# A change to a kernel

A Trainium2 kernel in Tile. Each change is traced through the code before it is run; then its result is given, and at the end why.

## The inputs

From the reference program:

~~~python
D_MODEL = 1024
BATCH = 1
SEQ = 512
DEPTH = 1
DEC_BATCH = 8
DEC_SEQ = 8
PAST_LEN = 2048
PAGE_SIZE = 128
D_CONV = D_MODEL
CONV_WIDTH = 3
HEAD_DIM = 64
N_HEADS = D_MODEL // HEAD_DIM
N_KV_HEADS = 4
GROUP = N_HEADS // N_KV_HEADS
WINDOW = 128
BLOCK = WINDOW
D_FF = 2816
Q_WIDTH = N_HEADS * HEAD_DIM
KV_WIDTH = N_KV_HEADS * HEAD_DIM
IN_WIDTH = 3 * D_CONV + Q_WIDTH + 2 * KV_WIDTH + 2 * D_MODEL
RMS_EPS = 1e-6
NEG_INF = -1e30
kernel_name = 'hybrid_conv_swa_sink_convffn_adaln_step'
_drawn_inputs = setup_inputs
def setup_inputs(seed: int = 0) -> dict:
    key = jax.random.key(seed)
    ks = jax.random.split(key, 24)
    f32 = jnp.float32
    def nrm(k, shape, scale=1.0):
        return jax.random.normal(k, shape, f32) * scale
    buf_len = min(WINDOW, PAST_LEN)
    return {
        'x_prompt': nrm(ks[0], (BATCH, SEQ, D_MODEL)),
        'x_sample': nrm(ks[1], (DEC_BATCH, DEC_SEQ, D_MODEL)),
        'c_prompt': nrm(ks[2], (BATCH, D_MODEL)),
        'c_sample': nrm(ks[3], (DEC_BATCH, D_MODEL)),
        'state_conv': nrm(ks[4], (DEPTH, DEC_BATCH, CONV_WIDTH - 1, D_CONV)),
        'cache_k_win': nrm(ks[5], (DEPTH, DEC_BATCH, buf_len, N_KV_HEADS, HEAD_DIM)),
        'cache_v_win': nrm(ks[6], (DEPTH, DEC_BATCH, buf_len, N_KV_HEADS, HEAD_DIM)),
        'state_ffn_conv': nrm(ks[7], (DEPTH, DEC_BATCH, CONV_WIDTH - 1, D_FF)),
        'norm1_g': 1.0 + nrm(ks[8], (DEPTH, D_MODEL), 0.01),
        'norm2_g': 1.0 + nrm(ks[9], (DEPTH, D_MODEL), 0.01),
        'w_ada': nrm(ks[10], (DEPTH, D_MODEL, 6 * D_MODEL), 0.3 * D_MODEL ** -0.5),
        'b_ada': nrm(ks[11], (DEPTH, 6 * D_MODEL), 0.01),
        'w_in': nrm(ks[12], (DEPTH, D_MODEL, IN_WIDTH), D_MODEL ** -0.5),
        'conv_w': nrm(ks[13], (DEPTH, CONV_WIDTH, D_CONV), CONV_WIDTH ** -0.5),
        'w_conv_out': nrm(ks[14], (DEPTH, D_CONV, D_MODEL), D_CONV ** -0.5),
        'attn_sinks': nrm(ks[15], (DEPTH, N_HEADS)),
        'w_attn_out': nrm(ks[16], (DEPTH, Q_WIDTH, D_MODEL), Q_WIDTH ** -0.5),
        'w_mix_out': nrm(ks[17], (DEPTH, D_MODEL, D_MODEL), D_MODEL ** -0.5),
        'w_up': nrm(ks[18], (DEPTH, D_MODEL, 2 * D_FF), D_MODEL ** -0.5),
        'ffn_conv_w': nrm(ks[19], (DEPTH, CONV_WIDTH, D_FF), CONV_WIDTH ** -0.5),
        'w_down': nrm(ks[20], (DEPTH, D_FF, D_MODEL), D_FF ** -0.5),
        'final_g': 1.0 + nrm(ks[21], (D_MODEL,), 0.01),
    }
def setup_inputs(seed=0):
    import zlib
    import numpy as np
    out = dict(_drawn_inputs(seed))
    spreads = {}
    factors = {'norm1_g': 11.233,
     'norm2_g': 180.612,
     'b_ada': 2.934,
     'attn_sinks': 200.0,
     'final_g': 160.653,
     'state_conv': 8.0,
     'state_ffn_conv': 5.763,
     'w_attn_out': 6.271}
    for name, (base, spread) in spreads.items():
        noise = np.random.default_rng([zlib.crc32(name.encode()), seed]).standard_normal(out[name].shape)
        drawn = base * np.exp(spread * noise) if base else spread * noise
        out[name] = __import__('jax').numpy.asarray(drawn.astype(out[name].dtype))
    for name, factor in factors.items():
        out[name] = (out[name] * factor).astype(out[name].dtype)
    return out
~~~

## The kernel

This version passes the check below. Parts that the changes do not touch are left out, as marked.

~~~python
from contextlib import ExitStack
import numpy as np
import concourse.bass as bass
import concourse.tile as tile
from concourse import mybir
from concourse._compat import with_exitstack
from concourse.masks import make_identity
F32 = mybir.dt.float32
F32R = mybir.dt.float32r
AF = mybir.ActivationFunctionType
ALU = mybir.AluOpType
AX = mybir.AxisListType
P = 128
# ... lines 14 to 18 left out
GRP = [(0, 256), (256, 576)]
# ... lines 20 to 44 left out
    row = np.arange(P)
# ... lines 46 to 51 left out
        at = CNS + q * 2 * P
# ... lines 53 to 61 left out
def step_kernel(ctx: ExitStack, tc: tile.TileContext, ins: dict, outs: list):
    nc = tc.nc
    PSUM = bass.MemoryType.PSUM
# ... lines 65 to 80 left out
    def aux():
        return pa.tile([P, 512], F32, tag="aux", name=nm("aux"))
# ... lines 83 to 130 left out
    def split_w_moved(raw):
# ... lines 132 to 135 left out
        pool.dma_start(lo.bitcast(F32), raw, accum_op=ALU.add)
# ... lines 137 to 155 left out
    def kstep(dst, w, xs, k, groups=(0, 1)):
# ... lines 157 to 159 left out
        for wt, x, st, sp_ in ((hi(k), xh, first, False), (hi(k), xl, False, False), (lo(k), xh, False, last)):
            for g in groups:
                matmul(dst[g], wt, x[:, GRP[g][0] : GRP[g][1]], start=st, stop=sp_)
# ... lines 163 to 170 left out
    def product_g(w, xs, g, bank=None, between=None):
        a = aux() if bank is None else bank
        dst = a[:, : GRP[g][1] - GRP[g][0]]
        for k in range(len(xs)):
            kstep({g: dst}, w, xs, k, (g,))
            if between is not None and k == between[0]:
                between[1]()
        return dst
    class PairOperands:
# ... lines 180 to 183 left out
        def sums(self):
            if not self.r:
                self.r = slot("r0"), slot("r1")
                for r, (hi, lo) in zip(self.r, self.x):
                    dve.tensor_tensor(out=r, in0=hi.bitcast(F32), in1=lo.bitcast(F32), op=ALU.add)
# ... lines 189 to 192 left out
            dve.tensor_tensor(out=t[:, b], in0=r1[:, b], in1=t[:, a], op=ALU.add)
# ... lines 194 to 222 left out
    class BesideOperands:
        def __init__(self, x0, x1, r0, r1, made):
            self.x, self.r, self.made = (x0, x1), (r0, r1), made
        def sums(self):
# ... lines 227 to 229 left out
            dve.tensor_tensor(out=t[:, b], in0=r1[:, b], in1=t[:, a], op=ALU.add)
# ... lines 231 to 250 left out
    class RawOperands:
# ... lines 252 to 258 left out
        def sums(self):
# ... lines 260 to 263 left out
            dve.tensor_tensor(out=t[:, b], in0=r1[:, b], in1=t[:, a], op=ALU.add)
# ... lines 265 to 298 left out
    def pair_weights(ra, rb, moved=""):
        c0, c1 = slice(0, 4), slice(4, 8)
        w = {}
        def add(out, x, y):
            dve.tensor_tensor(out=out, in0=x, in1=y, op=ALU.add)
# ... lines 304 to 308 left out
        def low(name, src):
            hi, lo = w[name]
            if name in moved:
                act.activation(lo, hi.bitcast(F32), AF.Copy, scale=-1.0)
                pool.dma_start(lo.bitcast(F32), src, accum_op=ALU.add)
# ... lines 314 to 317 left out
        def sums1():
            w["raw"] = slot("s3", shape=[P, 4, P])
            add(w["raw"], ra[:, c0], rb[:, c0])
            add(rb[:, c0], rb[:, c0], rb[:, c1])
        def sums2():
            add(ra[:, c0], ra[:, c0], rb[:, c0])
            add(ra[:, c1], ra[:, c1], ra[:, c0])
# ... lines 325 to 339 left out
    def pair_product(w, x, steps, out_a0, out_a1, out_b0, out_b1):
        X, Z = (aux()[:, :HT] for _ in range(2))
        Y = halves(mmps())[1][:, :HT]
        p5 = slot("p5")[:, :HT]
        def part(bank, wn, xn_, more=True):
            (hi, lo), xs = w[wn], x[xn_]
            for k in range(4):
                xh, xl = xs[k]
                passes = (hi(k), xh), (hi(k), xl), (lo(k), xh)
                for n, (wt, xx) in enumerate(passes):
                    matmul(
                        bank, wt, xx, start=not more and k + n == 0, stop=k + n == 5,
                        skip_group_check=more,
# ... lines 353 to 356 left out
        parts = [
# ... lines 358 to 362 left out
            (Z, "s4", "x11", lambda: out_a1(Z, p5, ALU.add)),
# ... lines 364 to 367 left out
        for at, (bank, wn, xn_, after) in enumerate(parts):
# ... lines 369 to 375 left out
    def load(dst, src):
        return tc.keep_in_program_order(nc.sync.dma_start(dst, src))
# ... lines 378 to 441 left out
    xTt = [wp.tile([P, 4, NT], F32, tag="oh", name=nm("xT"), bufs=2) for _ in range(2)]
    xT = [xTt[k // 4][:, k % 4, :] for k in range(NK)]
    def rows_rsqrt(out, src, n=P):
        dve.tensor_scalar(
            out=out, in0=src, scalar1=1.0 / D, scalar2=EPS, op0=ALU.mult, op1=ALU.add
# ... lines 447 to 455 left out
    def turn_in(i, hh):
        n = P if i < 4 else 64
        a = aux()
# ... lines 459 to 468 left out
    def turn_c():
        a = aux()
# ... lines 471 to 473 left out
        a = aux()
        transpose(a[:, :88], par, ident[:88, :88])
        dve.tensor_copy(out=parT, in_=a[:, :88])
    def factors(i0, i1):
        r = rs[:, i0:i1]
        dve.tensor_tensor(out=r, in0=part[:, 0, i0:i1], in1=part[:, 1, i0:i1], op=ALU.add)
        rows_rsqrt(r, r)
    def spread(dst, r, rows):
        matmul(
            dst, r.to_broadcast([P, P]), ident[:, rows[0] : rows[1]], start=True, stop=True
        )
    def spread_group(r, g, rows=(64, P)):
        a = aux()
# ... lines 487 to 493 left out
    def affine(out, sc_blk, g_col, n):
        dve.scalar_tensor_tensor(
# ... lines 496 to 499 left out
            op0=ALU.add,
            op1=ALU.mult,
# ... lines 502 to 504 left out
    def ada1_step(j):
        if j not in ada1_ps:
            ada1_ps[j] = aux()
# ... lines 508 to 514 left out
        row = slot("row", shape=[P, 256])
        act.copy(row, ada1_ps[j][:, :256])
        return row
    def ada1_turn(j, row):
        a = aux()
# ... lines 520 to 525 left out
        dve.tensor_tensor(
            out=out, in0=src[:, 0], in1=bias.unsqueeze(3).to_broadcast([P, 2, 2, 9]), op=ALU.add
        )
        dve.tensor_tensor(out=out, in0=out, in1=src[:, 1], op=ALU.add)
        affine(A1[:, k, :], 8 + 2 * j, 48 + 2 * j, 2)
    def normed(k):
        xn.append(slot("xn"))
        dve.tensor_tensor(out=xn[k], in0=xT[k], in1=R, op=ALU.mult)
    def h_parts(k):
# ... lines 535 to 537 left out
        pool.tensor_tensor(out=d, in0=d, in1=bc(A[:, 1:9]), op=ALU.mult)
        pool.tensor_tensor(out=d, in0=d, in1=bc(B[:, 1:9]), op=ALU.add)
        act.activation(pv(hi), pv(t), AF.Identity, scale=A[:, 0:1], bias=B[:, 0:1])
        done = act.activation(sv(hi), sv(t), AF.Copy).ins
        dve.tensor_scalar(
            out=pv(t), in0=pv(t), scalar1=A[:, 0:1], scalar2=B[:, 0:1], op0=ALU.mult, op1=ALU.add
# ... lines 544 to 560 left out
    wk_parts = [
        [wp.tile([P, NK, P], F32R, tag=tag, name=nm(tag), bufs=S_BUFS) for tag in ("whi", "wlo")]
        for _ in range(3)
# ... lines 564 to 574 left out
    def keep_warm(bank, n):
        for _ in range(n):
# ... lines 577 to 591 left out
    warm = aux()
    normed(0)
    normed(1)
    row = ada1_step(0)
# ... lines 596 to 605 left out
    kps = [halves(mmps()) for _ in range(2)]
# ... lines 607 to 612 left out
    kps.append([aux()[:, :256], aux()[:, :320]])
    row = ada1_step(1)
# ... lines 615 to 626 left out
        row = ada1_step(c)
# ... lines 628 to 668 left out
    V = [slot("V", shape=[P, 2, 256]) for _ in range(3)]
# ... lines 670 to 672 left out
        at = i * P if i < 4 else NT - P
        return t[:, at : at + P]
    for i in range(5):
        ps = aux()
# ... lines 677 to 687 left out
    for i in (3, 4):
        a = aux()
# ... lines 690 to 697 left out
    HALF = (slice(0, 64), slice(64, 128))
    KS, QS, ready = {}, {}, {}
    qS = slot("qS", shape=[P, 2, 2, 4, 2, 2, 8])
    qX = slot("qX", shape=[P, 2, 2, 4, 2, 8])
    def key_parts(hd):
        mine, other = HALF[hd % 2], HALF[1 - hd % 2]
        kh, kl = slot("kh", F32R, [P, 512]), slot("kl", F32R, [P, 512])
        split(kh[mine], kl[mine], pv(kT[hd // 2])[mine])
        for x in (kh, kl):
            nc.gpsimd.dma_start(x[other].bitcast(F32), x[mine].bitcast(F32))
        KS[hd] = kh, kl
    def queries(t, ps=None):
# ... lines 710 to 713 left out
        hd, g2 = t // 2, t % 2
        qq = [slot("q", F32R, [P, 512]) for _ in range(2)]
        for par in range(2):
            nc.scalar.activation(qq[par][HALF[par]], pv(ps)[HALF[par]], AF.Copy, scale=scale)
        for par in range(2):
            q, mine, other = qq[par], HALF[par], HALF[1 - par]
            nc.vector.scalar_tensor_tensor(
                out=low[mine], in0=pv(ps)[mine], scalar=scale, in1=q[mine].bitcast(F32),
                op0=ALU.mult, op1=ALU.subtract,
            )
            nc.gpsimd.dma_start(q[other].bitcast(F32), low[mine].bitcast(F32))
            QS[4 * hd + 2 * g2 + par] = q
            ready[hd] = ticks[0] + Q_TICKS
            dst = qS[:, hd // 2, :, :, par, g2, :] if par == hd % 2 else qX[:, hd // 2, :, :, g2, :]
            nc.vector.tensor_scalar(
                out=dst[mine], in0=sv(ps)[mine].rearrange("p (q b t) -> p q b t", q=2, b=4),
                scalar1=scale, scalar2=None, op0=ALU.mult,
            )
        if g2 == 1:
            par = 1 - hd % 2
            for q in range(2):
                nc.gpsimd.dma_start(
                    qS[HALF[1 - par], hd // 2, q, :, par, :, :].rearrange("p b g t -> p b (g t)"),
                    qX[HALF[par], hd // 2, q].rearrange("p b g t -> p b (g t)"),
# ... lines 738 to 747 left out
    nd = con[:, 0:256]
# ... lines 749 to 754 left out
    nc.vector.tensor_scalar(out=nsnk, in0=snk, scalar1=-1.0, scalar2=None, op0=ALU.mult)
    snks = cp.tile([P, 4], F32, tag="snks", name="snks")
    sel = cp.tile([P, 4, 4], F32, tag="sel", name="sel")
    nc.vector.tensor_tensor(
# ... lines 759 to 761 left out
        op=ALU.mult,
# ... lines 763 to 765 left out
    nc.vector.tensor_scalar(out=nsnks, in0=snks, scalar1=-1.0, scalar2=None, op0=ALU.mult)
    par2 = cp.tile([74, P], F32, tag="par2", name="par2")
    for dst, src in (
        (par2[:66], ins["ffn_conv_w"].rearrange("o a (r c) -> (o a r) c", c=P)),
        (par2[66:], ins["final_g"].rearrange("(r c) -> r c", c=P)),
    ):
        with tc.issue_after(h_ready[0]):
            tc.keep_in_program_order(nc.gpsimd.dma_start(dst, src))
    par2T = cp.tile([P, 74], F32, tag="par2T", name="par2T")
    def state_in(parts, nm_, n):
        t = cp.tile([P, n, 16], F32, tag=nm_, name=nm_)
        ps = aux()
# ... lines 778 to 783 left out
    ot = [wp.tile([P, 4, NT], F32, tag="oh", name=nm("o"), bufs=2) for _ in range(2)]
    def softmax(s, n, sinks, nsinks, w):
# ... lines 786 to 798 left out
        nc.vector.tensor_tensor(out=es, in0=sinks, in1=nmx, op=ALU.add)
        nc.scalar.activation(es, es, AF.Exp)
        nc.vector.tensor_tensor(out=den, in0=den, in1=es, op=ALU.add)
        nc.vector.reciprocal(out=den, in_=den)
        for x in range(n):
            nc.vector.tensor_scalar(
                out=s[x // 2][:, x % 2, :w], in0=s[x // 2][:, x % 2, :w],
                scalar1=den[:, x : x + 1], scalar2=None, op0=ALU.mult,
# ... lines 807 to 816 left out
                caches[q].append(t)
    def decode_scores(q, s, cV):
        kTc = []
        for raw, v in (caches[q][:2], caches[q][2:]):
            cV.append(v)
            a = aux()
            for b in range(2):
                for j in range(2):
                    at = (b * 2 + j) * P
                    transpose(a[:, at : at + P], raw[:, b, j * P : j * P + P], ident)
            t = slot("kTc", shape=[P, 2, 2, P])
            nc.scalar.copy(t.rearrange("p b j w -> p (b j w)"), a)
            kTc.append(t)
            yield False
        s += [slot("s", shape=[P, 2, 256]) for _ in range(2)]
        S = [aux() for _ in range(2)]
        for j in range(2):
            at = j * 256
            lhs = qS[:, j, q].rearrange("p b x g t -> p (b x g t)")
            for b in range(4):
                for hf in range(2):
                    matmul(
                        S[hf][32 * b : 32 * b + 32, at : at + P],
                        lhs[HALF[hf], 32 * b : 32 * b + 32],
                        kTc[b // 2][HALF[hf], b % 2, j, :],
                        start=True, stop=True,
                    )
            for hf in range(2):
                matmul(
                    S[hf][:, at + P : at + 2 * P], lhs[HALF[hf]], tok_cols(kT[j][HALF[hf]], 4),
                    start=True, stop=True,
                )
            for hf in range(2):
                hd = 2 * j + hf
                nc.vector.scalar_tensor_tensor(
                    out=s[j][:, hf, :], in0=nds[:, q, :], scalar=slo[:, hd : hd + 1],
                    in1=S[hf][:, at : at + 256], op0=ALU.mult, op1=ALU.add,
                )
            yield False
        softmax(s, 4, snks, nsnks, 256)
        yield False
    def decode_values(q, s, cV):
        pt = []
        for kt in range(2):
            a = aux()
            for hd in range(4):
                transpose(
                    a[:, hd * P : hd * P + P], s[hd // 2][:, hd % 2, kt * P : kt * P + P], ident
                )
            t = slot("pt", shape=[P, 512])
            nc.scalar.copy(t, a)
            pt.append(t)
            yield False
        yield False
        c = slice(512 + 32 * q, 512 + 32 * q + 32)
        for j in range(2):
            O = aux()
            matmul(O, vt(4)[:, j * P : j * P + P], pt[1], start=True, stop=False)
            p4 = pt[0].rearrange("p (h b r) -> p h b r", h=4, b=4)
            o4 = O.rearrange("p (h b r) -> p h b r", h=4, b=4)
            for b in range(4):
                matmul(
                    o4[:, :, b, :], cV[b // 2][:, b % 2, j * P : j * P + P], p4[:, :, b, :],
                    start=False, stop=(b == 3),
                )
            oX = slot("oX", shape=[P, 2, 32])
            for hf in range(2):
                src = O[HALF[hf]].rearrange("p (h b x g t) -> p h x g b t", h=4, b=4, x=2, g=2)
                src = src[:, 2 * j + hf]
                dst = ot[j][:, 2 * hf : 2 * hf + 2, c]
                nc.scalar.copy(
                    dst[HALF[hf]].rearrange("p g (b t) -> p g b t", b=4), src[:, hf]
                )
                nc.scalar.copy(
                    oX[HALF[hf]].rearrange("p g (b t) -> p g b t", b=4), src[:, 1 - hf]
                )
                nc.sync.dma_start(dst[HALF[1 - hf]], oX[HALF[hf]])
            yield False
    def prompt_scores(hd, i):
        w = 256 if i else P
# ... lines 897 to 915 stand in the diff
        pts = []
        for kt in range(2 if i else 1):
            a = aux()
            for par in range(2):
                for x in range(2):
                    at = (2 * par + x) * P
                    transpose(
                        a[:, at : at + P], ss[x][:, par, kt * P : kt * P + P], ident
                    )
            t = slot("pt", shape=[P, 512])
            nc.scalar.copy(t, a)
            pts.append(t)
        return pts
    def prompt_values(hd, i, pts):
        nkt = len(pts)
        O = aux()
        for n in range(2 * nkt):
            kt, par = n // 2, n % 2
            done = nc.tensor.matmul(
                O[HALF[par], :256],
                vt(i - nkt + 1 + kt)[:, hd * 64 : hd * 64 + 64],
                pts[kt][:, par * 256 : par * 256 + 256],
                start=(kt == 0), stop=(kt == nkt - 1),
            )
            if n:
                tc.keep_in_program_order(done)
        nc.scalar.copy(
            ot[hd // 2][:, 2 * (hd % 2) : 2 * (hd % 2) + 2, i * P : i * P + P],
            O[:, :256].rearrange("p (g c) -> p g c", g=2),
        )
    def attention():
        units = [(hd, i) for hd in range(4) for i in range(4)]
        s, pts = {}, {}
        for n in range(len(units) + 3):
            if n in CACHE_AT:
                cache_load(CACHE_AT.index(n))
            if n < len(units):
                hd, i = units[n]
                while 4 * hd + 3 not in QS or ticks[0] < ready[hd]:
                    yield False
                s[n] = prompt_scores(hd, i)
            yield False
            if n >= 3:
                prompt_values(*units[n - 3], pts.pop(n - 3))
            if 2 <= n <= len(units) + 1:
                pts[n - 2] = prompt_turn(units[n - 2][1], s.pop(n - 2))
            yield False
        filler[1] = .35
        before = None
        for n in range(3):
            s, more = [], []
            if n < 2:
                yield from decode_scores(n, s, more)
            if before is not None:
                yield from before
            before = decode_values(n, s, more)
    sto = cp.tile([P, NF, 18], F32, tag="sto", name="sto")
    def padded():
        t = slot("pad", shape=[P, 594])
        nc.gpsimd.memset(t[:, 0:2], 0.0)
        return t
    def b10(t):
        return t[:, 514:594].rearrange("p (b e) -> p b e", b=8)
    def conv(u, w0, w1, w2, st):
        nc.gpsimd.tensor_copy(out=b10(u)[:, :, 0:2], in_=st.rearrange("p (b e) -> p b e", b=8))
        y = slot("y", shape=[P, 594])
        act.activation(y[:, :592], u[:, 0:592], AF.Copy, scale=w0)
        conv_taps(y, u, w1, w2)
        return y
    def conv_taps(y, u, w1, w2):
        for at, w in ((1, w1), (2, w2)):
            dve.scalar_tensor_tensor(
                out=y[:, :592], in0=u[:, at : at + 592], scalar=w, in1=y[:, :592],
                op0=ALU.mult, op1=ALU.add,
            )
    def conv_times(ps, y):
        t = slot("cy")
        dve.tensor_tensor(out=pv(t), in0=pv(ps), in1=pv(y), op=ALU.mult)
        dve.tensor_tensor(out=b8(sv(t)), in0=b8(sv(ps)), in1=b10(y)[:, :, 0:8], op=ALU.mult)
        return t
# ... lines 996 to 1000 left out
    def state_out(n, dst_p, dst_s):
        for m0 in range(0, n, 4):
            c = min(4, n - m0)
            a = aux()
# ... lines 1005 to 1020 left out
    def modulation(c0):
        ps = aux()
        cols = [[None] * 4 for _ in range(NK)]
# ... lines 1024 to 1034 left out
        row = slot("row", shape=[P, 512])
        nc.scalar.copy(row, ps)
        t = aux()
# ... lines 1038 to 1041 left out
        nc.vector.tensor_tensor(
# ... lines 1043 to 1048 left out
            op=ALU.add,
# ... lines 1050 to 1081 left out
    def branch_outs(m):
        ts, ys = [slot("g") for _ in range(2)], ycv[m : m + 2]
        def first_half(e, ps):
            dve.tensor_tensor(out=ts[e][:, :HT], in0=ps, in1=ys[e][:, :HT], op=ALU.mult)
        def second_half(e, x, y, op):
            t, v = ts[e], ys[e]
            dve.tensor_tensor(out=t[:, HT:], in0=x, in1=y, op=op)
            dve.tensor_tensor(out=t[:, HT:512], in0=t[:, HT:512], in1=v[:, HT:512], op=ALU.mult)
            nc.gpsimd.tensor_tensor(out=b8(sv(t)), in0=b8(sv(t)), in1=b10(v)[:, :, 0:8], op=ALU.mult)
# ... lines 1091 to 1095 left out
    def gate_outs(x, m):
        ta, tb = (slot("sg") for _ in range(2))
# ... lines 1098 to 1122 left out
    def conv_outs(m):
        gs = [gate(0, m + e) for e in range(2)]
        ts = [slot("ya") for _ in range(2)]
        ya.extend(ts)
        late.extend(
            lambda t=t, g=g: dve.tensor_tensor(out=t, in0=t, in1=g, op=ALU.mult) for t, g in zip(ts, gs)
# ... lines 1129 to 1141 left out
    for m in range(NK):
        if m in (5, 6):
            src, dst = ((ins["cache_k_win"], nks), (ins["cache_v_win"], nvs))[m - 5]
            tc.keep_in_program_order(
                nc.gpsimd.dma_start(
                    dst[:, 0:120, :].rearrange("b (x w) c -> b x (w c)", x=2),
# ... lines 1148 to 1162 left out
        if m == 1:
            a = aux()
# ... lines 1165 to 1180 left out
        dve.tensor_tensor(out=u[:, 2:514], in0=pv(ps), in1=pv(c_sb), op=ALU.mult)
        dve.tensor_tensor(
            out=b10(u)[:, :, 2:10], in0=b8(sv(ps)), in1=b8(sv(c_sb)), op=ALU.mult
# ... lines 1184 to 1212 left out
    for n, at in plan.items():
# ... lines 1214 to 1246 left out
    for n, m in enumerate(turn):
# ... lines 1248 to 1266 left out
        dve.tensor_tensor(out=t, in0=ps, in1=t, op=ALU.mult)
        dve.tensor_tensor(out=t, in0=t, in1=ya[m], op=ALU.add)
# ... lines 1269 to 1283 left out
    def residual(ps, xt, blk, c0=0, c1=NT):
        p1 = min(c1, 512)
        dve.scalar_tensor_tensor(
            out=xt[:, c0:p1], in0=ps[:, : p1 - c0], scalar=modT[:, blk, 0:1], in1=xt[:, c0:p1],
            op0=ALU.mult, op1=ALU.add,
        )
        if c1 > 512:
            t = sp.tile([P, 64], F32, tag="rt", name=nm("rt"))
            dve.tensor_tensor(
                out=b8(t), in0=b8(ps[:, p1 - c0 :]), in1=bc(modT[:, blk, 1:9]), op=ALU.mult
            )
            dve.tensor_tensor(out=sv(xt), in0=sv(xt), in1=t, op=ALU.add)
    acc = slot("acc")
    def squares(xt, m, c0=0, c1=NT):
# ... lines 1298 to 1301 left out
        dve.tensor_tensor(
            out=acc[:, c0:c1], in0=acc[:, c0:c1], in1=sq[:, c0:c1], op=ALU.add
# ... lines 1304 to 1307 left out
    x1t = [wp.tile([P, 4, NT], F32, tag="oh", name=nm("x1"), bufs=2) for _ in range(2)]
# ... lines 1309 to 1350 left out
    def norm2_rows(g):
        a = aux()
# ... lines 1353 to 1357 left out
    h2 = [(slot("2h", F32R), slot("2l", F32R)) for _ in range(NK)]
    h2_raw = {}
    def norm2_scale(g, k):
# ... lines 1361 to 1365 left out
        dve.scalar_tensor_tensor(
            out=t[:, c0:p1], in0=x1[k][:, c0:p1], scalar=A2[:, k, 0:1], in1=R[g][:, : p1 - c0],
            op0=ALU.mult, op1=ALU.mult,
        )
        if c1 > 512:
            s = sv(t)
            nc.gpsimd.tensor_tensor(out=b8(s), in0=b8(sv(x1[k])), in1=bc(A2[:, k, 1:9]), op=ALU.mult)
            dve.tensor_tensor(out=s, in0=s, in1=R[g][:, p1 - c0 :], op=ALU.mult)
            nc.gpsimd.tensor_tensor(
                out=b8(s), in0=b8(s), in1=bc(modT[:, 24 + k, 1:9]), op=ALU.add
            )
        return t
    def norm2_parts(g, k, t):
# ... lines 1379 to 1383 left out
        dve.scalar_tensor_tensor(
            out=lo[:, c0:p1], in0=t[:, c0:p1], scalar=B, in1=hi[:, c0:p1].bitcast(F32),
            op0=ALU.add, op1=ALU.subtract,
# ... lines 1387 to 1421 left out
    class TokenTile:
        def __init__(self, i):
            self.i = i
            self.rows = slice(0, P) if i < 4 else slice(64, P)
            self.ps = [aux() for _ in range(2)]
# ... lines 1427 to 1431 left out
        def finish(self, queues):
            r, i = self.rows, self.i
            out = [slot("yo", shape=[P, 512]) for _ in range(2)]
            fr = r3[r, i : i + 1]
            act.activation(out[0][r], self.ps[0][r], AF.Copy, scale=fr)
            dve.tensor_scalar(
                out=out[1][r], in0=self.ps[1][r], scalar1=fr, scalar2=None, op0=ALU.mult
            )
            for hh, queue in enumerate(queues):
                cs = slice(hh * 512, hh * 512 + 512)
                dst = y_p[0, i * P : i * P + P, cs] if i < 4 else y_s.flatten_outer_dims()[:, cs]
                queue.dma_start(dst, out[hh][r])
# ... lines 1444 to 1486 left out
    class FfnPair(FfnTile):
# ... lines 1488 to 1510 left out
        def times(self):
            self.t = t = slot("cy")
            n = 512 - HT
            dve.tensor_tensor(out=t[:, :HT], in0=self.x0, in1=self.y[:, :HT], op=ALU.mult)
            dve.tensor_tensor(out=t[:, HT:512], in0=self.x1[:, :n], in1=self.y[:, HT:512], op=ALU.mult)
            nc.gpsimd.tensor_tensor(
                out=b8(sv(t)), in0=b8(self.x1[:, n:]), in1=b10(self.y)[:, :, 0:8], op=ALU.mult
# ... lines 1518 to 1520 left out
        for at in range(8):
# ... lines 1522 to 1541 left out
    acc2 = [mmps() for _ in range(2)]
    first = [halves(x) for x in acc2] + [None]
    pend = [(0, k) for k in range(NK)] + [(1, k) for k in (0, 4, 1, 5, 2, 6, 3, 7)]
    for at, (g, k) in enumerate(pend):
# ... lines 1546 to 1551 left out
        if at == 0:
            first[2] = [aux()[:, :256], aux()[:, :320]]
        if at < len(pend) - 2:
            for dst, w in zip(first, ws):
                kstep(dst, w, h2, k, (g,))
# ... lines 1557 to 1565 left out
    for dst, w in zip(first, ws):
        for g, k in pend[-2:]:
            kstep(dst, w, h2, k, (g,))
    made2, made3, fa, fc = {}, {}, [], []
    tiles = [FfnTile(m) for m in range(4)]
# ... lines 1571 to 1641 left out
    for m0, m1 in FCH:
        if m0:
            fa = []
        before = None
# ... lines 1646 to 1673 left out
        if m1 < NF:
            pairs = {m1: FfnPair(m1)}
            steps = None
            ps = [mmps() for _ in range(2)]
# ... lines 1678 to 1699 left out
    def summed(m, c0=0, c1=NT, last=False):
        sq = acc3 if m == 0 else slot("sq")
        act.activation(sq[:, c0:c1], x1[m][:, c0:c1], AF.Square)
        if m and not last:
            dve.tensor_tensor(
                out=acc3[:, c0:c1], in0=acc3[:, c0:c1], in1=sq[:, c0:c1], op=ALU.add
# ... lines 1706 to 1709 left out
    def final_rows(g, sq=None):
# ... lines 1711 to 1713 left out
        for n, x in enumerate(parts):
            for i in range(i0, i1):
                dst = a[:, (i - i0) * step : (i - i0) * step + 2]
                matmul(dst, tok_cols(x, i), ones[:, 0:2], start=n == 0, stop=n == len(parts) - 1)
# ... lines 1718 to 1750 left out
    for at, n in ((0, 3), (1, 2), (3, 3), (4, 1), (5, 1)):
# ... lines 1752 to 1770 left out
    after = {}
# ... lines 1772 to 1785 left out
        after = {4: 2 * n, 6: 2 * n + 1}
# ... lines 1787 to 1841 left out
~~~

## The check

Each version is built for the chip and then run in the instruction-level simulator with its race detector on. The run must end, and the outputs must be finite and agree with the reference within bounds. A version can fail by a data race, a semaphore race, a deadlock, NaN or inf, wrong values, a read of memory that it has not written, or a refusal by the build. The simulator fills memory that was never written with NaN and refuses most reads of bytes that still belong to an earlier tile. Tile gives a tile its slot at its first write; tiles of one tag take their slots in the order in which the code first writes them, while other ready work may be reordered; a deadlock over slots is found when the kernel is built.

## Change 1, to the kernel above

~~~diff
--- before.py
+++ after.py
@@ -897,19 +897,20 @@
         k0 = (i - 1) * P if i else 0
         ss = [slot("s", shape=[P, 2, 256]) for _ in range(2)]
         kh, kl = (x[:, k0 : k0 + 256] for x in KS[hd])
-        for x in range(2):
-            S = aux()
-            for e in range(2):
-                q = QS[4 * hd + 2 * x + e][:, i * P : i * P + P]
-                dst = S[:, e * 256 : e * 256 + 256]
-                matmul(dst, q, kh, start=True, stop=False)
-                matmul(dst, q, kl, start=False, stop=True)
-            for e in range(2):
-                nc.vector.scalar_tensor_tensor(
-                    out=ss[x][:, e, :w], in0=nd[:, 256 - w : 256],
-                    scalar=2.0 ** (-8.0 * (4 * hd + 2 * x + e + 1) / 16),
-                    in1=S[:, e * 256 : e * 256 + w], op0=ALU.mult, op1=ALU.add,
-                )
+        q = [QS[4 * hd + n][:, i * P : i * P + P] for n in range(4)]
+        S = [aux() for _ in range(2)]
+        dst = [S[n % 2][:, n // 2 * 256 : n // 2 * 256 + 256] for n in range(4)]
+        for n in range(4):
+            matmul(dst[n], q[n], kh, start=n < 2, stop=False, skip_group_check=True)
+        for n in range(4):
+            mine = HALF[n % 2]
+            matmul(dst[n], q[n][mine], kl[mine], start=False, stop=True, skip_group_check=True)
+        for n in (0, 2, 1, 3):
+            nc.vector.scalar_tensor_tensor(
+                out=ss[n // 2][:, n % 2, :w], in0=nd[:, 256 - w : 256],
+                scalar=2.0 ** (-8.0 * (4 * hd + n + 1) / 16),
+                in1=dst[n][:, :w], op0=ALU.mult, op1=ALU.add,
+            )
         softmax(ss, 4, snk[:, 4 * hd : 4 * hd + 4], nsnk[:, 4 * hd : 4 * hd + 4], w)
         return ss
     def prompt_turn(i, ss):
~~~

### Trace

1. The diff is one hunk, in `prompt_scores`.
- `q` becomes a list of the four query slices `QS[4*hd+n][:, i*P : i*P+P]`, each [128, 128] F32R.
- `S` becomes two `aux()` banks taken together. `dst[n]` is `S[n % 2]`, columns `n // 2 * 256` onward, 256 wide.
- Four first matmuls against `kh`, with `start=n < 2` and `skip_group_check=True`.
- Four second matmuls use only `q[n][mine]` and `kl[mine]` (64 rows), with `mine = HALF[n % 2]`.
- The evacuation order becomes 0, 2, 1, 3, into `ss[n // 2][:, n % 2, :w]`.
- No semaphore, tag or SBUF tile is added.

2. What do the operands hold? In `key_parts`, `split(kh[mine], kl[mine], ...)` writes one half and `dma_start(x[other]..., x[mine]...)` copies it to the other. Both halves of `kh` hold the key's high part and both halves of `kl` its low part.
In `queries`, the activation writes `qq[par][HALF[par]]`, the high part. `dma_start(q[other]..., low[mine]...)` puts the low part in the other half. The tile is stored as `QS[4 * hd + 2 * g2 + par]`, so `par` equals `n % 2`.
The old sum over 128 rows was qh·kh + ql·kh + qh·kl + ql·kl.

3. Does the new second matmul pick the high half? For n = 0, `HALF[0]` is rows 0 to 63 of a tile with par 0, its high part. For n = 3, `HALF[1]` is rows 64 to 127 of a tile with par 1, again high. The new sum is qh·kh + ql·kh + qh·kl, so only ql·kl is dropped. That term is a product of two rounding residues. `kstep` forms the same three terms: `(hi(k), xh), (hi(k), xl), (lo(k), xh)`. The residue's width depends on `split`, whose lines are left out. As a product of two small quantities, the dropped term is second order beside either kept cross term.

4. Does each head reach its own slot and slope? The old head index was `2 * x + e`, written to `ss[x][:, e]`. With n = 2x + e, `n // 2` is x and `n % 2` is e, and the exponent uses `4 * hd + n + 1`. For hd = 3, n = 2, the target is `ss[1][:, 0]`, the slope is 2^(-7.5), and the source is `S[0]` columns 256 onward, which `q[2]` produced. The mapping is consistent.

5. Do two open groups in a bank spoil each other? The Trainium skill, "PSUM — Partial Sum Buffer", states that a first matmul clears the written-bits of the whole bank on the quadrants it writes. A later matmul without the flag overwrites where the bit is clear and adds where it is set. It names this idiom as working when the groups use disjoint columns. Every output here covers 128 partitions, all four quadrants.
- n = 0: start, clears `S[0]`, writes columns 0 to 255, sets their bits.
- n = 1: start, does the same in `S[1]`.
- n = 2: no start, `S[0]` columns 256 to 511, bits clear, overwrites and sets.
- n = 3: likewise in `S[1]`.
- Second loop: all four find their bits set and add.

No further start touches either bank while the tiles are live. Stale data in columns 256 to 511 is overwritten, not summed, so no NaN enters.

6. Do row tiles collide in a bank? The 64-row matmuls start at SBUF partition 0 or 64, which makes them row tiles. The same skill page states that different row tiles must not write one bank at the same time. In the second loop, n = 0 and 2 use `HALF[0]` and write `S[0]`, while n = 1 and 3 use `HALF[1]` and write `S[1]`. Each bank receives 64-row writes from one row tile only, and the two tiles are live together, so they lie in different banks. The layout `S[n % 2]` separates the two tiles exactly.

7. What of a full-array write followed by a 64-row write in one bank? In `S[1]`, n = 3 of the first loop (rows 0 to 127) comes two instructions before n = 1 of the second (rows 64 to 127). In `S[0]`, n = 2 comes two before n = 0. In both cases the later matmul uses array rows that the earlier one occupies, so they are not disjoint tiles of one tiling mode. The Trainium skill, "TensorE: Matmul & The Clock Gate", states that matmuls start and end in program order, and that a weight load overlaps a running matmul when its row group differs. The measured collision concerns row tiles of one mode, which step 6 closed. This is the closest point of the change.

8. Is program order kept where the bits need it? n = 2 depends on the clear done by n = 0, although their columns are disjoint. Were n = 2 issued first, its bits would be stale and then cleared. Both write the one tile `S[0]` in one bank. Both read `kh`, and the loop in `attention` holds `prompt_scores` until `4 * hd + 3` is in `QS`, so `q[0]` is traced before `q[2]` is, and its DMA is queued earlier. The `matmul` wrapper is left out. `prompt_values` calls `nc.tensor.matmul` directly and adds `keep_in_program_order` itself. The printed lines issue n = 0 first and give no cause for an inversion.

9. Are the operands legal? Stationary and moving operands both start at partition 0 or both at 64, contraction 64, output 128 × 256 fp32, half a bank. A start of 64 is one of the allowed tile positions. VectorE reads one PSUM input, `dst[n][:, :w]`, and one SBUF input, `nd`.

10. Loop bounds by hand. For i = 0: w = 128, k0 = 0, 256 columns written and the first 128 read. For i = 2: k0 = 128, columns 128 to 383. For i = 3: k0 = 256, columns 256 to 511 of the [P, 512] key tiles, and query columns 384 to 511. Every read of `dst[n]` lies within written columns.

11. Can two simultaneous `aux` tiles deadlock? Before, the second bank was first written after the first one's matmuls. Now n = 0 of the second loop follows the first write of `S[1]`, so two slots must be free together. The pool's `bufs` is left out. Older attention banks are released by the `scalar_tensor_tensor` reads of `dst[n]`, by `nc.scalar.copy(t, a)` and by the copy from `O`, which depend on earlier units only. `decode_scores` holds `S = [aux() for _ in range(2)]` in the same generator with both written alternately, so the slot count admits that peak during attention. Filler work that holds `aux` across yields is printed only in part.

12. Neighbours on VectorE: n = 0 and 2 read `S[0]`, then 1 and 3 read `S[1]`. Tile orders each read against TensorE's writes to the same bank. No explicit wait was removed.

13. Weighing: the head mapping, the written-bits, the halves and the bounds all close, and no fault is certain. The riskiest new access is the 64-row accumulation into a shared bank, closed by `dst = [S[n % 2]...]` with `mine = HALF[n % 2]`, and by `start=n < 2`. The remaining possibilities, in order, are a bank conflict at the switch of tile size, a slot deadlock, and an inversion of n = 0 and n = 2. The version is expected to pass.

Verdict before the run: it passes the check (chance of passing: 82 in 100).

### Result

The version passed the check.

## Why change 1 passed

A near version failed with a data race:

~~~text
PsumBankConflict: PSUM bank conflict (core 0): PE WRITE(aux165_1037) and the earlier PE WRITE(aux165_1037) both use PSUM bank 6, partitions 0-31, and nothing orders them: the earlier instruction is PE instruction #529 and engine PE is only synchronized with PE instructions through #449. PSUM collision: two Tensor Engine matmuls from different row tiles (stationary operands at SBUF partitions 64 and 0, tiling mode 64x128) write the same PSUM bank quadrant (partitions 0-127 and 0-127) without ordering. The PE array runs different row tiles of one tiling mode concurrently; on trn2 this is NRT error 1004 (PSUM_COLLISION) at 4 or more fp32 columns per matmul and silently wrong sums at 1-2 columns [cut]
~~~

From that version to this one:

~~~diff
--- before.py
+++ after.py
@@ -900,11 +900,11 @@
         q = [QS[4 * hd + n][:, i * P : i * P + P] for n in range(4)]
         S = [aux() for _ in range(2)]
-        dst = [S[n // 2][:, n % 2 * 256 : n % 2 * 256 + 256] for n in range(4)]
+        dst = [S[n % 2][:, n // 2 * 256 : n // 2 * 256 + 256] for n in range(4)]
         for n in range(4):
-            matmul(dst[n], q[n], kh, start=n % 2 == 0, stop=False, skip_group_check=True)
-        for n in (0, 3, 2, 1):
+            matmul(dst[n], q[n], kh, start=n < 2, stop=False, skip_group_check=True)
+        for n in range(4):
             mine = HALF[n % 2]
             matmul(dst[n], q[n][mine], kl[mine], start=False, stop=True, skip_group_check=True)
-        for n in range(4):
+        for n in (0, 2, 1, 3):
             nc.vector.scalar_tensor_tensor(
                 out=ss[n // 2][:, n % 2, :w], in0=nd[:, 256 - w : 256],
~~~

The weakest place is the second loop, whose matmuls use 64 rows: `mine = HALF[n % 2]`, so operands start at SBUF partition 0 for n = 0, 2 and at 64 for n = 1, 3.

The deciding rule is in the message and in the Trainium skill, "PSUM — Partial Sum Buffer", which agree: different row tiles of one tiling mode must not write one bank quadrant unordered.

`dst = [S[n % 2]...]` keeps it. `S[0]` gets n = 0, 2 and `S[1]` gets n = 1, 3, so each bank sees one 64-row tile. `start=n < 2` gives each bank one clearing matmul, and the second group overwrites its own 256 columns.

The near version had `S[n // 2]`, putting n = 0, 1 in `S[0]` and n = 2, 3 in `S[1]`: both row tiles in each bank, on partitions 0-127. The order `(0, 3, 2, 1)` alternated tiles without ordering them. The message names one tile, `aux165_1037`, stationary operands at partitions 64 and 0, mode 64x128. In the order `(0, 3, 2, 1)` the first such pair is n = 3 and n = 2 in `S[1]`. At 256 columns the message predicts error 1004 on trn2; not run on a chip. Whether a 128-row write followed by a 64-row write into one bank is safe on the chip is also not run.

The trace in hindsight. Step 6 decided it, with step 5 closing the written-bits. 

Step 3 rested on the left-out `split`. Step 8 rested on the left-out `matmul` wrapper, and its "`q[0]` is traced before `q[2]`" is a guess, since the calls to `queries` are not printed. Step 11 rested on the unprinted `bufs` of `aux`.

The pass settles, for the build and simulator, that two slots are available, that the values agree without ql·kl, that the start order did no harm, and that the checker accepts step 7's change of tile size within a bank. It leaves step 7 open for the chip.

To carry over. When a change shortens matmul operands to 64-row slices starting at partitions 0 and 64, list for each PSUM bank which start partitions write its quadrants; within one tiling mode each bank quadrant needs a single row tile, or a wait or an explicit drain between the row tiles, because issue order alone does not separate them.
